# A change to a kernel

A Trainium2 kernel in raw Bass. Each change is traced through the code before it is run; then its result is given, and at the end why.

## The inputs

From the reference program:

~~~python
D_MODEL = 1024
BATCH = 1
SEQ = 512
DEPTH = 1
HEAD_DIM = 64
RWKV_HEADS = 16
RWKV_DIM = RWKV_HEADS * HEAD_DIM
DECAY_LORA = 64
AAA_LORA = 64
GATE_LORA = 160
GN_EPS = HEAD_DIM * 1e-5
RWKV_IN = 3 * RWKV_DIM + DECAY_LORA + AAA_LORA + GATE_LORA
DIL_GROUPS = ((128, 1), (512, 4), (2048, 16))
HEADS_PER_GROUP = 4
ATTN_HEADS = 3 * HEADS_PER_GROUP
ATTN_DIM = ATTN_HEADS * HEAD_DIM
ATTN_OUT_DIM = HEADS_PER_GROUP * HEAD_DIM
IN_SPLITS = (RWKV_DIM, RWKV_DIM, RWKV_DIM, DECAY_LORA, AAA_LORA, GATE_LORA,
             ATTN_DIM, ATTN_DIM, ATTN_DIM, D_MODEL, D_MODEL)
N_IN = RWKV_IN + 3 * ATTN_DIM + 2 * D_MODEL
MEM_LEN = 256
XATTN_HEADS = 4
XATTN_HEAD_DIM = D_MODEL // XATTN_HEADS
FFN_DIM = 4 * D_MODEL
NORM_EPS = 1e-6
DEPTH_2 = 2
F_WIDTH = D_MODEL
F_GROUP_DIM = 128
F_GROUPS = F_WIDTH // F_GROUP_DIM
RET_HEADS = 4
RET_DK = D_MODEL // RET_HEADS
RET_DV = D_MODEL // RET_HEADS
RET_QK = RET_HEADS * RET_DK
RET_V = RET_HEADS * RET_DV
CHUNK = 128
N_MOD = 6
def setup_inputs(seed=0):
    out = dict(first_inputs(seed))
    for name, value in second_inputs(seed + 1).items():
        if name != "x":
            out[name + "_2"] = value
    return out
def setup_inputs(seed=0):
    import zlib
    import numpy as np
    out = dict(_drawn_inputs(seed))
    spreads = {}
    factors = {'norm_mix_g': 3.945,
     'w2': 3.452,
     'a0': 4.133,
     'k_k': 5.35,
     'k_a': 3.173,
     'gn_w': 8.0,
     'gn_b': 8.0,
     'norm_x_g': 8.0,
     'norm_mem_g': 8.0,
     'norm_ffn_g': 3.089,
     'norm1_g_2': 7.319,
     'norm2_g_2': 6.045,
     'conv_b_2': 6.457,
     'final_g_2': 2.843}
    for name, (base, spread) in spreads.items():
        noise = np.random.default_rng([zlib.crc32(name.encode()), seed]).standard_normal(out[name].shape)
        drawn = base * np.exp(spread * noise) if base else spread * noise
        out[name] = __import__('jax').numpy.asarray(drawn.astype(out[name].dtype))
    for name, factor in factors.items():
        out[name] = (out[name] * factor).astype(out[name].dtype)
    return out
~~~

## The kernel

This version passes the check below. Parts that the changes do not touch are left out, as marked.

~~~python
import itertools
from contextlib import ExitStack
import numpy as np
import concourse.bass as bass
from concourse import mybir
P = 128
F32 = mybir.dt.float32
F32R = mybir.dt.float32r
ALU = mybir.AluOpType
ACT = mybir.ActivationFunctionType
AX_X = mybir.AxisListType.X
D = 1024
S = 512
M = 256
KT = D // P
TC = S // P
CH = 64
NC = S // CH
PAIRS = 8
# ... lines 20 to 23 left out
LAYERS = 2
RING, RAWS = 5, 3
# ... lines 26 to 28 left out
ARENA = 20128
UNIT = 1024
ADA = 48
ADA_ROWS = 32
ADA_CHUNKS, ADA_GROUPS = D // ADA_ROWS, P // ADA_ROWS
ADA_BLOCKS = LAYERS * ADA // (KT * ADA_GROUPS)
# ... lines 35 to 45 left out
for _l in range(LAYERS):
    PARAMS += [(f"norm1_{_l}", 8), (f"norm2_{_l}", 8), (f"ada_b{_l}", ADA)]
    PARAMS += [(f"conv{_i}_{_l}", 2 * FF2) for _i in range(3)] + [(f"conv_b{_l}", 2 * FF2)]
PCOL, PTOTAL = columns(PARAMS)
TABLE = [("ident", 128), ("ones", 128), ("heads", 128), ("centre", 128), ("strict", 64), ("incl", 64), ("level", 6 * 64),
# ... lines 51 to 56 stand in the diff
class Plan:
    def __init__(self):
        self.tiles, self.stages, self.source, self.conv, self.splits, self.gates = [], {}, [], [], {}, {}
    def unit(self, *source):
        self.source.append(source)
        return len(self.source) - 1
    def plain(self, name, weight, layer, col, n, row=0, k=KT, src="A1"):
# ... lines 64 to 73 left out
    def pairs(self, name, one, other, n):
        start = len(self.tiles)
        for j in range(n):
            for weight, layer, col, src in (one, other):
# ... lines 78 to 84 stand in the diff
        at = {}
        for which, j in order:
# ... lines 87 to 93 stand in the diff
        start = len(self.tiles)
        for c0 in range(0, cols, 512):
            w = min(512, cols - c0)
            per = UNIT // w
            us = [self.unit("rows", weight, layer, per * P * q, col + c0, w, per) for q in range(KT // per)]
# ... lines 99 to 107 left out
        for t, T in enumerate(self.tiles):
# ... lines 109 to 115 left out
        self.splits[name] = (len(self.conv), len(self.conv) + n)
# ... lines 117 to 119 left out
        self.splits[name] = (len(self.conv), len(self.conv) + 2 * KT)
# ... lines 121 to 123 left out
def make_plan():
# ... lines 125 to 156 left out
    before = "x_out"
    for c, (a, n) in enumerate(chunks_of(FF1)):
        p.plain(f"up{c}", "ffn_w1", 0, P * a, n)
        p.split(f"hidden{c}", "A2", n, before)
        p.plain(f"down{c}", "ffn_w2", 0, 0, 8, row=P * a, k=n, src="A2")
        before = f"down{c}"
    for l in range(LAYERS):
# ... lines 164 to 170 stand in the diff
            if h % 2 == 0:
                p.token_major(f"ret_v{l}_{h}", "w_in_2", l, 3072 + 256 * h, 512, TC)
            p.plain(f"ret_g{l}_{h}", "w_in_2", l, 4096 + 256 * h, 2)
        p.split(f"ret{l}", "A2", 8, f"fourier_out{l}")
# ... lines 175 to 178 left out
        before = f"ret_out{l}"
# ... lines 180 to 186 left out
def build_program(nc, plan, ap, out):
    tiles, stages, conv, splits = plan.tiles, plan.stages, plan.conv, plan.splits
    n_units = len(plan.source)
    last_block = {}
    for t, T in enumerate(tiles):
# ... lines 192 to 196 left out
        if i == len(tiles[t]["blocks"]) - 1:
            UNIT_FREE[u] = ("tile_done", t + 1)
# ... lines 199 to 202 left out
    with ctx:
# ... lines 204 to 206 left out
        def sem(name):
            if name not in sems:
                sems[name] = ctx.enter_context(nc.semaphore(name))
            return sems[name]
        w_raw = sb("w_raw", [P, RAWS, UNIT])
        w_hi = sb("w_hi", [P, RING, UNIT], F32R)
        w_lo = sb("w_lo", [P, RING, UNIT], F32R)
        with nc.sbuf_tensor("arena2", [P, 2 * KT * S], F32) as arena2:
            pass
        acts = {"A2": sb("act2", [P, 2, KT, S], F32R), "A1": sb("act1", [P, 2, KT, S], F32R)}
        with nc.sbuf_tensor("relu", [P, 2, S], F32) as RELU:
            pass
        acts["YA"] = sb("act_attn", [P, 2, 2, S], F32R)
        params = sb("params", [P, PTOTAL])
        table = sb("table", [P, TTOTAL])
        tmp = sb("tmp", [P, 2, S])
        with nc.sbuf_tensor("squares_r", [P, TC, 256], F32R) as squares_r:
# ... lines 224 to 229 left out
        with nc.sbuf_tensor("arena_r", [P, ARENA], F32R) as arena_r:
            pass
        arena = sb("arena", [P, ARENA])
        psum = ctx.enter_context(nc.psum_tensor("bank", [P, 8, 512], F32))
        banks = [psum[:, i, :] for i in range(8)]
        free_at = [0]
        def take(*shape):
            n = 1
            for x in shape:
                n *= x
            a = arena[:, free_at[0]:free_at[0] + n]
            free_at[0] += n
            assert free_at[0] <= ARENA, (free_at[0], ARENA)
            if len(shape) == 2:
                return a.rearrange("p (a b) -> p a b", b=shape[1])
            if len(shape) == 3:
                return a.rearrange("p (a b c) -> p a b c", b=shape[1], c=shape[2])
            return a
# ... lines 248 to 255 left out
        MERGED = take(KT, S)
        gate_buf = take(2, S)
        base = free_at[0]
        free_at[0] = 0
        RAW = take(2, 520)
# ... lines 261 to 266 left out
        DIFF, RK, CS = square_sum[:], squares[:, 0, :], squares[:, 1, :]
# ... lines 268 to 283 left out
        arena, free_at[0] = arena2, 0
# ... lines 285 to 287 left out
        free_at[0] = 5 * KT * S // 4 + 3 * S
        YT, YSQ, BO1 = (take(S) for _ in range(3))
        arena = main_arena
# ... lines 291 to 294 left out
        free_at[0] = ATT_AT
        QK = take(12, S)
        VT = take(TC, 768)
        PT = take(2 * 1280)
# ... lines 299 to 301 left out
        free_at[0] = GATES_AT
# ... lines 303 to 305 left out
        free_at[0] = base
# ... lines 307 to 319 left out
        free_at[0] = base
# ... lines 321 to 324 left out
        free_at[0] = base
        DFT = take(DFT_COLS)
# ... lines 327 to 329 left out
        HAS_SINE = DFT[:, 896:897]
        UF = take(2, S)
# ... lines 332 to 341 stand in the diff
        RET_AT = free_at[0]
# ... lines 343 to 358 left out
        RP_HI = acts["A2"][:, :, KT - 2:KT, :]
        free_at[0] = base
        FRAW = take(2, 528)
        CONV = take(2, 2, S)
# ... lines 363 to 371 left out
        spare = small[:, 4 * ADA - 1:4 * ADA]
# ... lines 373 to 379 left out
        def bank_of(t):
            return tiles[t]["bank"]
        def evacuated(eng, t):
            eng.wait_ge(sem(f"bank_free{bank_of(t)}"), tiles[t]["use"])
# ... lines 384 to 402 left out
        def units_until(end):
            at = {}
            for j, t in enumerate(NOW[0] + NOW[1]):
                for i, (u, _, _) in enumerate(tiles[t]["blocks"]):
                    at[u] = KT * j + i
            return max([min(at)] + [u + RING for u in at if at[u] <= end])
        assert sum(map(sum, SLOTS)) == KT * (len(NOW[0]) + len(NOW[1])) and sum(map(sum, SLOTS[:TC])) == KT * len(NOW[0])
        def tile_done(eng, t):
# ... lines 411 to 422 stand in the diff
                 ("tA", "a"), ("D5", "v"), ("tB", "a"), ("X5", "a"), ("TAX", "a"), ("N", "v"), ("RM", "v"),
# ... lines 424 to 434 left out
        def made(eng, name, p):
# ... lines 436 to 504 left out
            return RING - 1 - tiles[t1]["blocks"][-1][0] + tiles[t0]["blocks"][0][0]
# ... lines 506 to 525 left out
        def _(sp):
            first_up = min(u for u, _, _ in tiles[stages["up0"][0]]["blocks"])
            for u in range(n_units):
                n = u - first_up - 3 - ADA_LATE
                for i in (ada_units(n) if 0 <= n < ADA_SPAN else ()):
# ... lines 531 to 534 left out
                    sp.dma_start(ADA_W[:, i % 4, :], ap["ada"][i]).then_inc(sem(f"ada_landed{i % 4}"), 16)
# ... lines 536 to 543 left out
                if u == 0:
                    sp.dma_start(params[:, 0:KT], ap["params"][:, 0:KT]).then_inc(sem("ld_gain"), 16)
                sp.dma_start(w_raw[:, k, :], ap["weights"][u]).then_inc(sem(f"w_landed{k}"), 16)
# ... lines 547 to 549 left out
                if u == 2:
                    sp.dma_start(table[:, 0:256], ap["table"][:, 0:256]).then_inc(sem("ld_table"), 16)
                    sp.dma_start(params[:, KT:PTOTAL], ap["params"][:, KT:PTOTAL]).then_inc(sem("ld_params"), 16)
# ... lines 553 to 559 left out
        def _(pool):
            done = [0]
            def low_weights(end):
                for u in range(done[0], min(end, n_units)):
# ... lines 564 to 566 left out
                    pool.wait_ge(sem("w_high" if u else "first_high"), u + 1)
                    if u >= RING:
                        unit_free(pool, u - RING)
                    for c in range(0, UNIT, UNIT // 4):
# ... lines 571 to 577 stand in the diff
                    ins.then_inc(sem("w_low"), 1)
                done[0] = max(done[0], min(end, n_units))
# ... lines 580 to 585 left out
                low_weights(max(u for u, _, _ in tiles[t]["blocks"]) + 1 + ahead if t is not None else AHEAD)
# ... lines 587 to 597 left out
        def _(pe):
            seen = {"low": 0, "weights": 0}
            def tile(t, first_conv, n=S, only=None, half=None, norm=None, scaled=True, inside=None):
                T = tiles[t]
# ... lines 602 to 608 left out
                dst = banks[bank_of(t)]
                for i, (u, col, k) in enumerate(T["blocks"]):
# ... lines 611 to 617 left out
                    made = first_conv + late + k + 1
                    if not scaled:
                        pe.wait_ge(sem("x_low"), k + 1)
                    elif made > seen["low"]:
                        pe.wait_ge(sem("low_done"), made)
# ... lines 623 to 625 left out
                    if T["rows"]:
                        w = T["width"]
                        xs = [src[:, q, k, T["token"] * P:(T["token"] + 1) * P] for q in range(2)]
                        wh, wl = w_hi[:, s, col:col + w], w_lo[:, s, col:col + w]
# ... lines 630 to 633 left out
                    else:
                        wh, wl = w_hi[:, s, col:col + P], w_lo[:, s, col:col + P]
                        xh, xl = src[:, 0, k, cols], src[:, 1, k, cols]
# ... lines 637 to 641 left out
                        mm = nc.tensor.matmul(o, wl, xh, start=False, stop=last)
                    if last_block[u] == (t, i) and not last and half != 0:
                        mm.then_inc(sem("unit_used"), 1)
                if last and half != 0:
# ... lines 646 to 651 stand in the diff
                pe.wait_ge(sem("sq_used"), s)
                if requests[0]:
# ... lines 654 to 716 left out
                n = len(tiles[t1 - 3]["blocks"])
# ... lines 718 to 762 left out
                for k in range(len(tiles[ts[0]]["blocks"]) if ts else 0):
# ... lines 764 to 774 left out
            def gate_tile(name, split, j, blocks=range(KT)):
                for k in blocks:
# ... lines 777 to 783 stand in the diff
            q0, n_mix = stages["qk0"][0], splits["n_mix"][0]
# ... lines 785 to 810 left out
            def scores(it):
                m, c = it // TC, it % TC
                if it == 0:
                    all_evacuated(pe, "v0")
                    pe.wait_ge(sem("low_done"), splits["n_mix"][1])
# ... lines 816 to 844 left out
                    pe.wait_ge(sem("tmp_ready"), splits["y_attn"][0] + 1)
# ... lines 846 to 984 left out
            pe.wait_ge(sem("tmp_ready"), splits["y_attn"][0] + 2)
# ... lines 986 to 1195 left out
                    pe.wait_ge(sem("tmp_ready"), splits["x_o"][0] + 2 * hd)
# ... lines 1197 to 1245 left out
            for l in range(LAYERS):
# ... lines 1247 to 1265 left out
                def fourier_tokens(p):
                    n = KT // 2 * l + p
# ... lines 1268 to 1275 stand in the diff
                    for r in range(2):
                        nc.tensor.matmul(o[:, 4 - 2 * r:256:4], PF[:, 2 * r + 1, p, :], QUARTER_SIN[r], start=True, stop=True)
# ... lines 1278 to 1280 left out
                    mm.then_inc(sem("f_made"), 1)
# ... lines 1282 to 1334 left out
                        pe.wait_ge(sem("tmp_ready"), splits[f"ret{l}"][0] + 2 * hd)
# ... lines 1336 to 1378 left out
        def _(act):
            ahead = [0]
            counts = {}
            def done(ins, signal, wait=False):
                counts[signal] = counts.get(signal, 0) + 1
                ins.then_inc(sem(signal), 1)
                if wait:
                    act.wait_ge(sem(signal), counts[signal])
            def follow(t):
                T = tiles[t]
                again = T["rows"] and tiles[t + 1]["blocks"][0][0] == T["blocks"][0][0]
                last = min(max(u for u, _, _ in T["blocks"]) + (0 if again else 3), n_units - 1)
                if t == len(tiles) - 1:
                    last = n_units - 1
                cast_to(last)
# ... lines 1394 to 1403 stand in the diff
                    follow(t)
                tile_done(act, t)
                nc.scalar.activation(dst, banks[bank_of(t)][:, 0:n], func, scale=scale).then_inc(
                    sem(f"bank_free{bank_of(t)}"), 1)
            def take_high(t, dst, n=S, scale=1.0):
                if not tiles[t]["rows"]:
                    follow(t)
                tile_done(act, t)
                nc.scalar.activation(dst, banks[bank_of(t)][:, 0:n], ACT.Copy, scale=scale).then_inc(sem("xa_high"), 1)
            def high(q, shift=None, src=None):
                buf, j, free_after, cols = conv[q]
                act.wait_ge(sem("tmp_ready"), q + 1)
                if free_after:
                    tile_done(act, free_after - 1)
                if splits["n_mem"][0] <= q < splits["n_mem"][1]:
                    cols = slice(0, M)
                o, x = acts[buf][:, 0, j, cols], split_source(q, cols) if src is None else src
                ins = nc.scalar.copy(o, x) if shift is None else nc.scalar.activation(o, x, ACT.Identity, bias=shift)
                ins.then_inc(sem("high_done"), 1)
            def take_together(ts, take, ahead):
                us = sorted({u for t in ts for u, _, _ in tiles[t]["blocks"]})
# ... lines 1425 to 1429 left out
                    cast_to(max(u for t in range(stages[name][0], stages[name][0] + count) for u, _, _ in tiles[t]["blocks"]))
# ... lines 1431 to 1465 left out
                    cast_to(tiles[t0 + KT - 1]["blocks"][-1][0])
# ... lines 1467 to 1493 left out
                    nc.scalar.copy(w_hi[:, 0, UNIT // 2:UNIT], w_raw[:, 0, UNIT // 2:UNIT]).then_inc(sem("w_high"), 1)
# ... lines 1495 to 1516 left out
            act.dma_start(LW_DA, ap["lora_w"][0, :, 0, :]).then_inc(sem("lw_landed"), 16)
            act.dma_start(LW_G, ap["lora_w"][0, :, 1:3, :]).then_inc(sem("lw_g_landed"), 16)
# ... lines 1519 to 1526 left out
                        if tiles[t]["rows"]:
# ... lines 1528 to 1606 left out
            for p in range(PAIRS):
# ... lines 1608 to 1613 left out
                    act.dma_start(LW_DA, ap["lora_w"][p + 1, :, 0, :]).then_inc(sem("lw_landed"), 16)
# ... lines 1615 to 1636 left out
                def gate(i):
                    j, t = gates[i]
                    take_tile(t, GATES[:, j, :], func=ACT.Sigmoid)
# ... lines 1640 to 1669 left out
                if p:
                    side_made(act, "zg", p - 1)
                    nc.scalar.copy(GATE, banks[7][:]).then_inc(sem("side_emptied"), 1)
# ... lines 1673 to 1677 left out
                if p:
                    act.wait_ge(sem("gate_weights_low"), p)
                    act.dma_start(LW_G, ap["lora_w"][p, :, 1:3, :]).then_inc(sem("lw_g_landed"), 16)
# ... lines 1681 to 1704 left out
            for j, t in enumerate(range(*stages["gate_r"])):
                evacuated(act, stages["attn_out"][0] + j)
                take_tile(t, GATES[:, j, :], func=ACT.Sigmoid)
# ... lines 1708 to 1716 stand in the diff
                    tile_done(act, t)
                    nc.scalar.activation(gate_buf[:, i % 2, :], banks[bank_of(t)][:], ACT.Sigmoid).then_inc(
                        sem(f"bank_free{bank_of(t)}"), 1)
                    counts["gate_ready"] = i + 1
                    follow(t + 1)
# ... lines 1722 to 1742 left out
            def take_memory(t):
                T = tiles[t]
                take_high(t, VM_HI[:, T["token"], T["col"]:T["col"] + T["width"]], T["width"])
            t0, t1 = stages["mem_v"]
            cast_to(tiles[t0]["blocks"][-1][0])
# ... lines 1748 to 1784 left out
            for j in range(KT):
# ... lines 1786 to 1789 left out
                nc.scalar.activation(acts["A1"][:, 0, j, :], H[:, j, :], ACT.Identity, scale=prm("g_ffn", j)).then_inc(
                    sem("high_done"), 1)
                square("ffn", j, H[:, j, :])
            cast_opening("up0", 5)
            for c, _ in enumerate(chunks_of(FF1)):
                q = splits[f"hidden{c}"][0]
                t0, t1 = stages[f"up{c}"]
                for t in range(t0, t1):
# ... lines 1798 to 1800 left out
                    act.wait_ge(sem("low_done"), q + t - t0 - 1)
                    nc.scalar.activation(tmp[:, (q + t - t0) % 2, :], RELU[:, i % 2, :], ACT.Square).then_inc(
                        sem("tmp_ready"), 1)
# ... lines 1804 to 1806 left out
                else:
                    for t in range(*stages[f"down{c}"]):
# ... lines 1809 to 1814 stand in the diff
                    nc.scalar.copy(square_sum[:], banks[6][:]).then_inc(sem("residual_copied"), 1)
                t0 = stages[f"fourier_in{l}"][0]
                for j in range(KT + 2):
                    if j < KT:
                        if KT * l + j >= 2:
                            act.wait_ge(sem("f_folded"), KT * l + j - 1)
                        take_tile(t0 + j, UF[:, j % 2, :])
                    if 1 <= j <= KT:
                        g = KT * l + j - 1
                        act.wait_ge(sem("f_feat"), g + 1)
# ... lines 1825 to 1854 stand in the diff
                    t0 = stages[f"ret_v{l}_{hd}"][0]
                    last = tiles[t0]["blocks"][-1][0]
                    for t in range(t0, t0 + TC):
# ... lines 1858 to 1860 left out
                        for i, values in enumerate((RV, RV_NEXT)):
                            src, shift = banks[bank_of(t)][:, 256 * i:256 * (i + 1)], ret_shift[:, TC * i + c:TC * i + c + 1]
                            done(nc.scalar.activation(values[:, c, :], src, ACT.Copy, scale=-1.0 / 256, accum_out=shift),
                                 "ret_meant", wait=True)
                            ins = nc.scalar.activation(values[:, c, :], src, ACT.Identity, bias=shift)
                        ins.then_inc(sem(f"bank_free{bank_of(t)}"), 1)
# ... lines 1867 to 1874 left out
                for hd in range(XH):
# ... lines 1876 to 1879 left out
                    if hd == 0:
                        act.wait_ge(sem("gate_used"), counts["gate_ready"])
# ... lines 1882 to 1888 left out
                        cast_to(tiles[stages[f"ret_v{l}_0"][0]]["blocks"][-1][0])
                        rotated_high(0, 1, RK_HI, RKY)
                        take_values(0)
                    for t in range(*stages[f"ret_g{l}_{hd}"]):
                        i = t - stages[f"ret_g{l}_{hd}"][0]
                        if n:
                            act.wait_ge(sem("tmp_ready"), splits[f"ret{l}"][0] + 2 * hd)
# ... lines 1896 to 1913 left out
                            cast_to(tiles[stages[f"ret_v{l}_{hd + 1}"][0]]["blocks"][-1][0])
# ... lines 1915 to 1963 left out
        def _(dve):
            counts = {}
            V_ = nc.vector
            def do(ins, signal="vector_step", value=None):
                if value is None:
                    value = counts[signal] = counts.get(signal, 0) + 1
                ins.then_inc(sem(signal), 1)
                dve.wait_ge(sem(signal), value)
            def take_tile(t, make_op):
                tile_done(dve, t)
                do(make_op(banks[bank_of(t)]), f"bank_free{bank_of(t)}", tiles[t]["use"])
# ... lines 1975 to 1982 left out
            def low(q, shift=None, src=None):
                buf, j, _, cols = conv[q]
                if splits["n_mem"][0] <= q < splits["n_mem"][1]:
                    cols = slice(0, M)
                dve.wait_ge(sem("high_done"), q + 1)
                o, h = acts[buf][:, 1, j, cols], acts[buf][:, 0, j, cols].bitcast(F32)
                x = split_source(q, cols) if src is None else src
                if shift is None:
                    do(V_.tensor_tensor(o, x, h, ALU.subtract), "low_done")
                else:
                    do(V_.scalar_tensor_tensor(o, x, shift, h, ALU.add, ALU.subtract), "low_done")
            def low_weights(u):
                k = u % RING
                dve.wait_ge(sem("w_high"), u + 1)
# ... lines 1997 to 2070 left out
                do(ins, *((f"bank_free{bank_of(t)}", tiles[t]["use"]) if h else ("half_taken", half_tile(name, j) + 1)))
# ... lines 2072 to 2137 left out
                do(V_.scalar_tensor_tensor(acts["A2"][:, 1, j, :], H[:, j, :], prm("g_mix", j),
                                           acts["A2"][:, 0, j, :].bitcast(F32), ALU.mult, ALU.subtract), "x_low")
# ... lines 2140 to 2222 left out
                    do(V_.tensor_copy(tmp[:, q_attn % 2, :], banks[7][:]), "tmp_ready")
# ... lines 2224 to 2227 left out
            do(V_.tensor_copy(tmp[:, (q_attn + 1) % 2, :], banks[7][:]), "tmp_ready")
# ... lines 2229 to 2469 left out
                    do(V_.tensor_copy(tmp[:, (q + j) % 2, :], YB[:, j, :]), "tmp_ready")
# ... lines 2471 to 2475 left out
            def gate():
                i = counts["gates"] = counts.get("gates", -1) + 1
                return gate_buf[:, i % 2, :]
            def gated_pairs(name, first, j0=0, j1=KT):
                for j in range(j0, j1):
                    g = gate()
                    evacuated(dve, plan.gates[name][0][j])
                    dst = MERGED[:, j, :] if first else g
                    take_tile(plan.gates[name][1][j], lambda b: V_.tensor_tensor(dst, g, b[:], ALU.mult))
                    if first:
                        do(V_.memset(spare, 0.0), "gate_used")
                    else:
                        do(V_.tensor_tensor(MERGED[:, j, :], MERGED[:, j, :], g, ALU.add), "gate_used")
                        do(V_.memset(spare, 0.0), "tmp_ready")
# ... lines 2490 to 2493 left out
                do(V_.tensor_tensor(tmp[:, (q + j) % 2, :], MERGED[:, j, :], GATES[:, j, :], ALU.add), "tmp_ready")
# ... lines 2495 to 2514 left out
                cols = slice(tiles[t]["col"], tiles[t]["col"] + S)
# ... lines 2516 to 2558 left out
                    do(V_.tensor_copy(tmp[:, q % 2, :], banks[6 + d][:]), "tmp_ready")
# ... lines 2560 to 2563 left out
                dve.wait_ge(sem("high_done"), splits["n_ffn"][0] + j + 1)
                do(V_.scalar_tensor_tensor(acts["A1"][:, 1, j, :], H[:, j, :], prm("g_ffn", j),
                                           acts["A1"][:, 0, j, :].bitcast(F32), ALU.mult, ALU.subtract), "low_done")
# ... lines 2567 to 2593 left out
            for c, _ in enumerate(chunks_of(FF1)):
# ... lines 2595 to 2601 left out
                def behind(j):
                    modulate(16 * c + 8 + j)
                    l = 16 * c + 8 + j - (ADA_SPAN + ADA_LATE + 2)
                    if 0 <= l < LAYERS:
                        dve.wait_ge(sem("ada_summed"), ADA_BLOCKS)
                        do(V_.tensor_tensor(mods[:, ADA * l:ADA * (l + 1)], banks[6][:, ADA * l:ADA * (l + 1)],
                                            prm(f"ada_b{l}", 0, ADA), ALU.add))
                        for i in range(2):
                            do(V_.scalar_tensor_tensor(scaled[:, 16 * l + 8 * i:16 * l + 8 * i + 8],
                                                       mods[:, ADA * l + 24 * i + 8:ADA * l + 24 * i + 16], 1.0,
                                                       prm(f"norm{i + 1}_{l}", 0, 8), ALU.add, ALU.mult))
                    if l == LAYERS:
                        do(V_.tensor_tensor(both_gains, scaled[:, 0:KT], prm("g_final", 0, KT), ALU.mult))
# ... lines 2615 to 2620 left out
            for l in range(LAYERS):
# ... lines 2622 to 2630 left out
                def fold(j):
# ... lines 2632 to 2635 left out
                    u, o = UF[:, j % 2, :], FOLDED[:, j % 2, :]
                    do(V_.tensor_tensor(HALF_SUM, u[:, 0:256], u[:, 256:512], ALU.add))
# ... lines 2638 to 2652 stand in the diff
                        if l == 0:
                            dve.wait_ge(sem("residual_copied"), 1)
# ... lines 2655 to 2669 stand in the diff
                    tile_done(dve, t0 + 1)
                    do(V_.tensor_tensor(ROT[:, 0, :], b0[:], COS, ALU.mult))
                    do(V_.tensor_tensor(ROT[:, 1, :], b1[:], SIN, ALU.mult))
                    do(V_.tensor_tensor(dst[:, 0, :], ROT[:, 0, :], ROT[:, 1, :], ALU.subtract))
# ... lines 2674 to 2721 left out
                        do(V_.tensor_tensor(tmp[:, q % 2, :], RY[:, d, :], banks[6][:], ALU.mult), "tmp_ready")
# ... lines 2723 to 2736 left out
                    def gated(j, d):
                        i = FF2 * l + a + j
                        for half in range(2):
                            evacuated(dve, t0 + 2 * j + half)
                            raw, o, col = FRAW[:, half, :], CONV[:, i % 2, half, :], FF2 * half + a + j
                            do(V_.tensor_scalar(o, raw[:, 7:7 + S], prm(f"conv0_{l}", col), prm(f"conv_b{l}", col),
                                                ALU.mult, ALU.add))
                            do(V_.scalar_tensor_tensor(o, raw[:, 8:8 + S], prm(f"conv1_{l}", col), o, ALU.mult, ALU.add))
                            do(V_.scalar_tensor_tensor(o, raw[:, 9:9 + S], prm(f"conv2_{l}", col), o, ALU.mult, ALU.add),
                               "conv_done")
                        dve.wait_ge(sem("gelu"), i + 1)
                        do(V_.tensor_tensor(d, CONV[:, i % 2, 0, :], CONV[:, i % 2, 1, :], ALU.mult), "tmp_ready")
# ... lines 2749 to 2809 left out
    return dict(table=table, dist=dist, dft=np.concatenate(dft, 1).astype(f), rotary=rotary,
                strips=np.stack(strips).astype(f))
def feature_major(a):
    return a.T.reshape(-1, P, a.shape[0]).transpose(1, 0, 2)
# ... lines 2814 to 2817 left out
def lay_out(inputs, plan):
# ... lines 2819 to 2825 left out
    group = [np.arange(P) + P * (2 * g + half) for half in range(2) for g in range(3)]
    q, v = np.concatenate(group), np.concatenate(group) + 1536
    order = np.concatenate([q[0:384], q[0:384] + 768, q[384:], q[384:] + 768, v])
    names["w_in_attn"] = w_in[:, :, 3360 + order]
# ... lines 2830 to 2835 stand in the diff
        if src[0] == "blocks":
            _, name, layer, row, col, k, b0, n = src
# ... lines 2838 to 2841 left out
        elif src[0] == "rows":
            _, name, layer, row, col, w, per = src
# ... lines 2844 to 2846 left out
    ada = x["ada_w_2"].reshape(LAYERS, ADA_CHUNKS, ADA_ROWS, ADA * P).transpose(1, 2, 0, 3)
    ada = ada.reshape(ADA_CHUNKS, ADA_ROWS, ADA_BLOCKS, ADA_GROUPS, UNIT).transpose(2, 0, 3, 1, 4)
    ada = ada.reshape(LAYERS * ADA, P, UNIT)
    w2, a2, g2 = x["w2"][0], x["a2"][0], x["g2"][0]
    lora = np.zeros((PAIRS, P, 4, P), f)
    for p in range(PAIRS):
        c = slice(P * p, P * (p + 1))
        lora[p, 0:64, 0], lora[p, 64:128, 0] = w2[:, c], a2[:, c]
        lora[p, :, 1], lora[p, 0:96, 2] = g2[0:128, c], np.tile(g2[128:160, c], (3, 1))
# ... lines 2856 to 2859 left out
    for l in range(LAYERS):
        vec[f"norm1_{l}"], vec[f"norm2_{l}"] = x["norm1_g_2"][l], x["norm2_g_2"][l]
        vec[f"ada_b{l}"], vec[f"conv_b{l}"] = x["ada_b_2"][l], x["conv_b_2"][l]
# ... lines 2863 to 2869 stand in the diff
def kernel(**inputs):
    import concourse.bacc as bacc
    from concourse.bass_utils import run_bass_kernel_spmd
    plan = make_plan()
    arrays = lay_out(inputs, plan)
# ... lines 2875 to 2882 left out
~~~

## The check

Each version is built for the chip and then run in the instruction-level simulator with its race detector on. The run must end, and the outputs must be finite and agree with the reference within bounds. A version can fail by a data race, a semaphore race, a deadlock, NaN or inf, wrong values, a read of memory that it has not written, or a refusal by the build. The simulator fills memory that was never written with NaN and refuses most reads of bytes that still belong to an earlier tile. The race detector takes semaphore waits and drains, with what follows from them, as order. Queue order serves between TensorE's matmuls and transposes, except in the row-tile case below; on another engine it does not order a compute instruction's write after an earlier compute instruction's read, whatever the distance. It also counts as data races, when nothing orders them, two engines on one PSUM bank and 32-partition quadrant, reads included; two matmuls from different row tiles of one tiling mode into one bank and quadrant; and two Pool instructions in which different Q7 cores both read or both write the same 16 partitions, the cores being counted from each operand's start partition. A wait on an engine's compute instruction covers its earlier compute instructions. Most reads of SBUF or PSUM bytes last written under another tensor's name are refused, padding included.

## Change 1, to the kernel above

~~~diff
--- before.py
+++ after.py
@@ -51,6 +51,7 @@
          ("ident_c", 64), ("reset", 512), ("quads", ADA_GROUPS)]
 TCOL, TTOTAL = columns(TABLE)
 HALF_WAVES = S // 2 + 1
+EVEN = HALF_WAVES + 1
 DFT_COLS = 7 * P + 1
 def chunks_of(n, size=8):
     return [(a, min(size, n - a)) for a in range(0, n, size)]
@@ -78,7 +79,7 @@
                 u = self.unit("blocks", weight, layer, 0, col + P * j, KT, 0, KT)
                 self.tiles.append(dict(blocks=[(u, P * i, i) for i in range(KT)], src=src, rows=False))
         self.stages[name] = (start, len(self.tiles))
-    def gated(self, name, gate, other, n):
+    def gated(self, name, gate, other, n, parts=False):
         start, order = len(self.tiles), [(0, 0), (0, 1)]
         for j in range(n):
             order += [(1, j)] + ([(0, j + 2)] if j + 2 < n else [])
@@ -87,7 +88,8 @@
             weight, layer, col, src = (gate, other)[which]
             u = self.unit("blocks", weight, layer, 0, col + P * j, KT, 0, KT)
             at[which, j] = len(self.tiles)
-            self.tiles.append(dict(blocks=[(u, P * i, i) for i in range(KT)], src=src, rows=False))
+            order_in = range(KT) if which == 0 or not parts else [i + KT // 2 * h for i in range(KT // 2) for h in range(2)]
+            self.tiles.append(dict(blocks=[(u, P * i, i) for i in order_in], src=src, rows=False))
         self.stages[name] = (start, len(self.tiles))
         self.gates[name] = [at[0, j] for j in range(n)], [at[1, j] for j in range(n)]
     def token_major(self, name, weight, layer, col, cols, token_tiles, src="A1"):
@@ -164,7 +166,7 @@
         p.split_halves(f"n1_{l}", "A1", "up3" if l == 0 else f"ff_in{l - 1}_2")
         p.plain(f"fourier_in{l}", "w_in_2", l, 0, 8)
         p.split(f"fourier{l}", "A2", 8, before)
-        p.gated(f"fourier_out{l}", ("w_in_2", l, 5120, "A1"), ("w_fourier_2", l, 0, "A2"), 8)
+        p.gated(f"fourier_out{l}", ("w_in_2", l, 5120, "A1"), ("w_fourier_2", l, 0, "A2"), 8, parts=True)
         for h in range(XH):
             p.plain(f"ret_q{l}_{h}", "w_in_2", l, 1024 + 256 * h, 2)
             p.plain(f"ret_k{l}_{h}", "w_in_2", l, 2048 + 256 * h, 2)
@@ -332,10 +334,14 @@
         FOLDED = take(2, S)
         HALF_SUM = take(256)
         PF = take(2 * TC, KT // 2, P)
-        MIRRORED = take(KT // 2, S)
-        SINES = take(HALF_WAVES)
-        NYQUIST = take(S)
-        assert free_at[0] <= base + 4 * UNIT + ADA * P
+        W_SUMS = take(2, UNIT)
+        NYQUIST_AT = free_at[0]
+        take(EVEN)
+        NYQUIST_W_AT = free_at[0]
+        take(UNIT)
+        NYQUIST, NYQUIST_W = arena_r[:, NYQUIST_AT:NYQUIST_AT + EVEN], arena_r[:, NYQUIST_W_AT:NYQUIST_W_AT + UNIT]
+        spectrum, spectrum32 = acts["A2"], arena2[:].rearrange("p (q k s) -> p q k s", q=2, k=KT)
+        nyquist_raw = tmp[:].rearrange("p a s -> p (a s)")
         free_at[0] = base
         COS = reset
         SIN = take(S)
@@ -411,12 +417,18 @@
             eng.wait_ge(sem("tile_done"), t + 1)
         VALUE_UNITS = [b[0] for b in tiles[stages["mem_v"][0]]["blocks"][::2]] + [
             b[0] for b in tiles[stages["mem_v"][0] + 2]["blocks"][::2]]
+        FOURIER_TILES = [t for l in range(LAYERS) for t in plan.gates[f"fourier_out{l}"][1]]
+        FOURIER_UNITS = [tiles[t]["blocks"][0][0] for t in FOURIER_TILES]
         BY_VECTOR = [VALUE_UNITS[3], VALUE_UNITS[6], tiles[stages["x_q"][0] + 1]["blocks"][0][0]]
         def low_made(eng, u):
             if u in BY_VECTOR:
                 eng.wait_ge(sem("w_low_vector"), BY_VECTOR.index(u) + 1)
             else:
                 eng.wait_ge(sem("w_low"), u + 1 - sum(1 for v in BY_VECTOR if v <= u))
+        def weights_of(u):
+            if u in FOURIER_UNITS:
+                return W_SUMS[:, FOURIER_UNITS.index(u) % 2, :]
+            return w_raw[:, u % RAWS, :]
         STEPS = [("aB", "v"), ("bM", "v"), ("X0", "a"), ("P1", "v"), ("kM", "v"), ("D1", "v"), ("tV", "a"),
                  ("P2", "v"), ("X1", "a"), ("zz", "a"), ("D2", "v"), ("X2", "a"), ("P3", "v"), ("D3", "v"),
                  ("tK", "a"), ("P4", "v"), ("X3", "a"), ("D4", "v"), ("Z", "a"), ("X4", "a"), ("P5", "v"),
@@ -571,7 +583,7 @@
                         if u == 0 and c == UNIT // 2:
                             pool.wait_ge(sem("w_high"), 1)
                         cols = slice(c, c + UNIT // 4)
-                        ins = nc.gpsimd.tensor_tensor(w_lo[:, k, cols], w_raw[:, u % RAWS, cols], w_hi[:, k, cols].bitcast(F32),
+                        ins = nc.gpsimd.tensor_tensor(w_lo[:, k, cols], weights_of(u)[:, cols], w_hi[:, k, cols].bitcast(F32),
                                                       ALU.subtract)
                         if u < 2 and c < UNIT - UNIT // 4:
                             ins.then_inc(sem("first_low"), 1)
@@ -646,6 +658,30 @@
                     mm.then_inc(sem("tile_done"), 1)
                 elif last and norm:
                     mm.then_inc(sem("half_done"), 1)
+            def fourier_tile(i):
+                t, (l, j) = FOURIER_TILES[i], divmod(i, KT)
+                T, even, odd = tiles[FOURIER_TILES[i]], banks[bank_of(FOURIER_TILES[i])], banks[5 + i % 2]
+                evacuated(pe, T["previous"])
+                if i >= 2:
+                    evacuated(pe, FOURIER_TILES[i - 2])
+                for n, (u, col, k) in enumerate(T["blocks"]):
+                    if u + 1 > seen["weights"]:
+                        low_made(pe, u)
+                        seen["weights"] = u + 1
+                    made = splits[f"fourier{l}"][0] + n + 1
+                    if made > seen["low"]:
+                        pe.wait_ge(sem("low_done"), made)
+                        seen["low"] = made
+                    s, o = u % RING, (odd if k >= KT // 2 else even)[:, 0:EVEN]
+                    wh, wl = w_hi[:, s, col:col + P], w_lo[:, s, col:col + P]
+                    xh, xl = spectrum[:, 0, k, 0:EVEN], spectrum[:, 1, k, 0:EVEN]
+                    nc.tensor.matmul(o, wh, xh, start=n < 2, stop=False)
+                    nc.tensor.matmul(o, wh, xl, start=False, stop=False)
+                    nc.tensor.matmul(o, wl, xh, start=False, stop=k == KT - 1)
+                if j == 0:
+                    pe.wait_ge(sem("f_rows"), l + 1)
+                nc.tensor.matmul(even[:, 0:EVEN], NYQUIST_W[:, P * j:P * (j + 1)], NYQUIST, start=False, stop=True).then_inc(
+                    sem("tile_done"), 1)
             requests = [0]
             def sum_last(name, n=S):
                 s = squares_before(name) + KT - 1
@@ -777,7 +813,10 @@
                     tile(plan.gates[name][0][j], splits[split][0], only=k)
             def gated_stage(name, one, other, done=0):
                 for t in range(stages[name][0] + done, stages[name][1]):
-                    tile(t, splits[one if t in plan.gates[name][0] else other][0])
+                    if t in FOURIER_TILES:
+                        fourier_tile(FOURIER_TILES.index(t))
+                    else:
+                        tile(t, splits[one if t in plan.gates[name][0] else other][0])
             pe.wait_ge(sem("warm_ready"), 1)
             for _ in range(3):
                 nc.tensor.matmul(banks[7][:], tmp[:, 0, 0:P], tmp[:, 0, :], start=True, stop=True)
@@ -1268,8 +1307,8 @@
                     pe.wait_ge(sem("f_features"), 2 * n + 2)
                     if n == 0:
                         pe.wait_ge(sem("residual_copied"), 1)
-                    if n >= 2:
-                        pe.wait_ge(sem("f_unfolded"), n - 1)
+                    if p >= 2:
+                        pe.wait_ge(sem("low_done"), splits[f"fourier{l}"][0] + 2 * (p - 1))
                     b = banks[6 + p % 2]
                     cosines(b, lambda i: PF[:, i, p, :])
                     o = b[:, HALF_WAVES - 1:512]
@@ -1394,10 +1433,13 @@
             def cast_to(last):
                 while ahead[0] <= last:
                     u, k = ahead[0], ahead[0] % RING
-                    act.wait_ge(sem(f"w_landed{u % RAWS}"), 16 * (u // RAWS + 1))
+                    if u in FOURIER_UNITS:
+                        act.wait_ge(sem("w_summed"), FOURIER_UNITS.index(u) + 1)
+                    else:
+                        act.wait_ge(sem(f"w_landed{u % RAWS}"), 16 * (u // RAWS + 1))
                     if u >= RING:
                         unit_free(act, u - RING)
-                    nc.scalar.copy(w_hi[:, k, :], w_raw[:, u % RAWS, :]).then_inc(sem("w_high"), 1)
+                    nc.scalar.copy(w_hi[:, k, :], weights_of(u)).then_inc(sem("w_high"), 1)
                     ahead[0] += 1
             def take_tile(t, dst, n=S, func=ACT.Copy, scale=1.0, b0=0):
                 if t not in NOW[0] and t not in NOW[1] and not tiles[t]["rows"]:
@@ -1708,9 +1750,10 @@
                 high(q + j)
             act.dma_start(MEM, ap["mem"]).then_inc(sem("ld_mem"), 16)
             act.dma_start(H, ap["x"]).then_inc(sem("ld_x"), 16)
-            def gates(t_gates):
-                for t in t_gates:
+            def gates(t_gates, behind=lambda j: None):
+                for j, t in enumerate(t_gates):
                     i = counts.get("gate_ready", 0)
+                    behind(j - 2)
                     if i >= 2:
                         act.wait_ge(sem("gate_used"), i - 1)
                     follow(t)
@@ -1809,6 +1852,8 @@
                         follow(t)
             for l in range(LAYERS):
                 act.dma_start(DFT, ap["dft"]).then_inc(sem("fourier_tables"), 16)
+                act.wait_ge(sem("low_done"), splits[f"n1_{l}"][0])
+                act.dma_start(nyquist_raw, ap["nyquist_w"][l]).then_inc(sem("ld_nyquist"), 16)
                 high_halves(f"n1_{l}", f"n1_{l}" if l else "final", f"fourier_in{l}", shifts_of(l, 0))
                 if l == 0:
                     act.wait_ge(sem("residual_spread"), 1)
@@ -1825,30 +1870,28 @@
                         p, i = divmod(j - 1, 2)
                         done(nc.scalar.copy(PF[:, :, p, CH * i:CH * (i + 1)],
                                             banks[4 + i][:].rearrange("p (c f) -> p c f", f=CH)), "f_features")
+                    if j >= 3 and j % 2:
+                        p = (j - 3) // 2
+                        act.wait_ge(sem("f_made"), KT // 2 * l + p + 1)
+                        b = banks[6 + p % 2]
+                        nc.scalar.copy(spectrum[:, 0, p, 0:EVEN], b[:, 0:EVEN]).then_inc(sem("high_done"), 1)
+                        nc.scalar.activation(spectrum[:, 0, KT // 2 + p, 1:S // 2], b[:, HALF_WAVES:S], ACT.Copy,
+                                             scale=HAS_SINE).then_inc(sem("high_done"), 1)
                     if j >= KT:
                         follow(plan.gates[f"fourier_out{l}"][0][j - KT])
-                    if j >= 3 and j % 2:
-                        p = (j - 3) // 2
-                        n = KT // 2 * l + p
-                        act.wait_ge(sem("f_made"), n + 1)
-                        if n:
-                            act.wait_ge(sem("f_unfolded"), n)
-                        done(nc.scalar.activation(SINES[:, 1:256], banks[6 + p % 2][:, HALF_WAVES:512], ACT.Copy,
-                                                  scale=HAS_SINE), "f_sines")
-                    if j >= 4 and j % 2 == 0:
-                        high(splits[f"fourier{l}"][0] + (j - 4) // 2)
+                    if j == 4:
+                        act.wait_ge(sem("ld_nyquist"), 16 * (l + 1))
+                        done(nc.scalar.copy(NYQUIST_W, nyquist_raw), "f_rows_rounded")
                 act.wait_ge(sem("f_nyquist"), l + 1)
-                nc.scalar.copy(NYQUIST[0:KT, HALF_WAVES:S], banks[4][0:KT, 255:0:-1])
-                done(nc.scalar.copy(NYQUIST[0:KT, 0:HALF_WAVES], banks[4][0:KT, 0:HALF_WAVES]), "f_last_rows", wait=True)
-                high(splits[f"fourier{l}"][0] + 3)
-                act.wait_ge(sem("f_unfolded"), KT // 2 * (l + 1))
-                for i in range(2):
-                    act.dma_start(MIRRORED[CH * i:CH * i + 1, :, :], NYQUIST[i:KT:2, :]).then_inc(
-                        sem("f_rows_placed"), 16)
-                act.wait_ge(sem("f_rows_placed"), 32 * (l + 1))
-                for p in range(KT // 2):
-                    high(splits[f"fourier{l}"][0] + 4 + p, src=MIRRORED[:, p, :])
-                gates(plan.gates[f"fourier_out{l}"][0])
+                for i in (0, 2):
+                    done(nc.scalar.copy(NYQUIST[32 * i:32 * i + KT, :], banks[4][0:KT, 0:EVEN]), "f_rows_high")
+                def odd_copy(j):
+                    if j >= 0:
+                        tile_done(act, FOURIER_TILES[KT * l + j])
+                        done(nc.scalar.copy(UF[:, j % 2, 0:HALF_WAVES], banks[5 + j % 2][:, 0:HALF_WAVES]), "odd_copied")
+                gates(plan.gates[f"fourier_out{l}"][0], odd_copy)
+                odd_copy(KT - 2)
+                odd_copy(KT - 1)
                 def take_values(hd):
                     if XH * l + hd:
                         act.wait_ge(sem("ret_y"), 2 * (XH * l + hd))
@@ -2638,15 +2681,27 @@
                     do(V_.tensor_tensor(o[:, 256:512], u[:, 0:256], u[:, 256:512], ALU.subtract))
                     do(V_.tensor_tensor(o[:, 0:P], HALF_SUM[:, 0:P], HALF_SUM[:, P:256], ALU.add))
                     do(V_.tensor_tensor(o[:, P:256], HALF_SUM[:, 0:P], HALF_SUM[:, P:256], ALU.subtract), "f_folded")
-                def unfold(p):
-                    q = splits[f"fourier{l}"][0] + p
-                    b, d, m = banks[6 + p % 2][:, 0:HALF_WAVES], tmp[:, q % 2, :], MIRRORED[:, p, :]
-                    dve.wait_ge(sem("f_sines"), KT // 2 * l + p + 1)
-                    do(V_.tensor_tensor(m[:, 0:HALF_WAVES], b, SINES, ALU.subtract))
-                    do(V_.tensor_tensor(d[:, 0:HALF_WAVES], b, SINES, ALU.add))
-                    do(V_.tensor_copy(d[:, HALF_WAVES:S], m[:, 255:0:-1]), "tmp_ready")
-                    do(V_.tensor_copy(m[:, HALF_WAVES:S], d[:, 255:0:-1]), "f_unfolded")
-                do(V_.memset(SINES, 0.0))
+                def low_spectrum(p):
+                    q, b = splits[f"fourier{l}"][0] + 2 * p, banks[6 + p % 2]
+                    dve.wait_ge(sem("high_done"), q + 2)
+                    do(V_.tensor_tensor(spectrum[:, 1, p, 0:EVEN], b[:, 0:EVEN], spectrum[:, 0, p, 0:EVEN].bitcast(F32),
+                                        ALU.subtract), "low_done")
+                    odd = spectrum[:, :, KT // 2 + p, 1:S // 2]
+                    do(V_.scalar_tensor_tensor(odd[:, 1, :], b[:, HALF_WAVES:S], HAS_SINE, odd[:, 0, :].bitcast(F32),
+                                               ALU.mult, ALU.subtract), "low_done")
+                def weight_sums(j):
+                    i = KT * l + j
+                    u = FOURIER_UNITS[i]
+                    dve.wait_ge(sem(f"w_landed{u % RAWS}"), 16 * (u // RAWS + 1))
+                    if i >= 2:
+                        low_made(dve, FOURIER_UNITS[i - 2])
+                    raw, h = w_raw[:, u % RAWS, :], UNIT // 2
+                    do(V_.tensor_tensor(W_SUMS[:, i % 2, 0:h], raw[:, 0:h], raw[:, h:UNIT], ALU.add))
+                    do(V_.tensor_tensor(W_SUMS[:, i % 2, h:UNIT], raw[:, 0:h], raw[:, h:UNIT], ALU.subtract), "w_summed")
+                odds = spectrum32[:, :, KT // 2:KT, :]
+                do(V_.memset(odds[:, :, :, 0:1], 0.0))
+                do(V_.memset(odds[:, :, :, S // 2:EVEN], 0.0))
+                do(V_.memset(arena[:, NYQUIST_AT:NYQUIST_AT + EVEN], 0.0))
                 for j in range(KT + 2):
                     if j < KT:
                         fold(j)
@@ -2655,15 +2710,31 @@
                             do(V_.scalar_tensor_tensor(H[:, j, :], H[:, j, :], prm("g_final", j), square_sum[:], ALU.mult,
                                                        ALU.mult))
                     if j >= 3 and j % 2:
-                        unfold((j - 3) // 2)
-                    if j >= 4 and j % 2 == 0:
-                        low(splits[f"fourier{l}"][0] + (j - 4) // 2)
-                for p in range(KT // 2):
-                    do(V_.memset(spare, 0.0), "tmp_ready")
-                low(splits[f"fourier{l}"][0] + 3)
-                for p in range(KT // 2):
-                    low(splits[f"fourier{l}"][0] + 4 + p, src=MIRRORED[:, p, :])
-                gated_pairs(f"fourier_out{l}", True)
+                        low_spectrum((j - 3) // 2)
+                    if j == KT:
+                        rows = slice(64, 96)
+                        dve.wait_ge(sem("f_rows_rounded"), l + 1)
+                        do(V_.tensor_tensor(NYQUIST_W[rows, :], nyquist_raw[rows, :], NYQUIST_W[rows, :].bitcast(F32),
+                                            ALU.subtract))
+                        weight_sums(0)
+                        weight_sums(1)
+                V_.memset(spare, 0.0).then_inc(sem("tmp_ready"), KT)
+                counts["tmp_ready"] += KT
+                dve.wait_ge(sem("tmp_ready"), counts["tmp_ready"])
+                dve.wait_ge(sem("f_rows_high"), 2 * (l + 1))
+                do(V_.tensor_tensor(NYQUIST[32:32 + KT, :], banks[4][0:KT, 0:EVEN], NYQUIST[0:KT, :].bitcast(F32),
+                                    ALU.subtract), "f_rows")
+                for j in range(KT):
+                    g, dst, t = gate(), MERGED[:, j, :], FOURIER_TILES[KT * l + j]
+                    even, odd = banks[bank_of(t)], UF[:, j % 2, :]
+                    dve.wait_ge(sem("odd_copied"), KT * l + j + 1)
+                    do(V_.tensor_tensor(dst[:, 0:HALF_WAVES], even[:, 0:HALF_WAVES], odd[:, 0:HALF_WAVES], ALU.add))
+                    do(V_.tensor_tensor(dst[:, HALF_WAVES:S], even[:, 255:0:-1], odd[:, 255:0:-1], ALU.subtract),
+                       f"bank_free{bank_of(t)}", tiles[t]["use"])
+                    evacuated(dve, plan.gates[f"fourier_out{l}"][0][j])
+                    do(V_.tensor_tensor(dst, dst, g, ALU.mult), "gate_used")
+                    if j + 2 < KT:
+                        weight_sums(j + 2)
                 def rotate(hd, what, dst):
                     t0 = stages[f"ret_{what}{l}_{hd}"][0]
                     b0, b1 = banks[bank_of(t0)], banks[bank_of(t0 + 1)]
@@ -2830,6 +2901,10 @@
     first = np.concatenate([P * g + np.arange(CH) for g in range(KT)])
     second = np.concatenate([P * g + np.append(CH, P - np.arange(1, CH)) for g in range(KT)])
     names["w_fourier_2"] = x["w_fourier_2"][:, np.concatenate([first, second]), :]
+    names["w_fourier_2"][:, KT * CH + CH * np.arange(KT), :] = 0
+    nyquist = np.zeros((LAYERS, P, UNIT), x["w_fourier_2"].dtype)
+    for i in range(3):
+        nyquist[:, 32 * i:32 * i + KT, :] = x["w_fourier_2"][:, P * np.arange(KT) + CH, :]
     f = np.float32
     weights = np.zeros((len(plan.source), P, UNIT), f)
     for u, src in enumerate(plan.source):
@@ -2863,7 +2938,7 @@
         for i in range(3):
             vec[f"conv{i}_{l}"] = x["conv_w_2"][l, i]
     params = np.concatenate([vec[n].reshape(-1, P).T for n, _ in PARAMS], 1)
-    arrays = dict(weights=weights, ada=ada, lora_w=lora, params=params, x=feature_major(x["x"][0]),
+    arrays = dict(weights=weights, ada=ada, lora_w=lora, nyquist_w=nyquist.astype(f), params=params, x=feature_major(x["x"][0]),
                   mem=feature_major(x["mem"][0]))
     arrays.update(constant_arrays())
     return {k: np.ascontiguousarray(v) for k, v in arrays.items()}
~~~

### Trace

1. The diff in order, without judgement.
 - `EVEN = HALF_WAVES + 1`: HALF_WAVES is 257, so EVEN is 258.
 - `gated(..., parts=True)`: block order of the eight Fourier output tiles per layer becomes 0,4,1,5,2,6,3,7.
 - Arena layout: MIRRORED, SINES and the old NYQUIST go. `W_SUMS`, `NYQUIST` and `NYQUIST_W` come (the last two as `arena_r` views). `spectrum` is act2, `spectrum32` is arena2, `nyquist_raw` is tmp.
 - `FOURIER_TILES`, `FOURIER_UNITS`, `weights_of`: units whose raw weights are replaced by W_SUMS; Pool's subtract uses it.
 - `fourier_tile`: PE, banks 5 and 6 for the odd half, semaphores low_done, f_rows, tile_done; `gated_stage` calls it.
 - `fourier_tokens`: waits on low_done in place of f_unfolded.
 - ACT: cast_to waits w_summed; `gates` gets `behind`; a DMA to tmp; spectrum copies; Nyquist rows; odd_copy.
 - DVE: low_spectrum, weight_sums, three memsets, f_rows, the combine loop.
 - Host: Nyquist rows of the weights moved into `nyquist_w`.

2. Space and shapes. The removed takes are 2048+257+512 = 2817 columns and the new ones 2048+258+1024 = 3330, a growth of 513 columns inside ARENA, which `take` asserts; the totals before this point are left out. `nyquist_raw` is [128, 1024], equal to UNIT. `even[:, 255:0:-1]` has 255 columns, and so does `dst[:, 257:512]`. Each output bank holds 258 fp32, below 512. These close.

3. Does the unit ring deadlock? Units of a stage run g0, g1, o0, g2, o1, g3, o2 at offsets 0 to 6. At j=8 ACT runs `follow` on g0 and casts through offset 3, which needs w_summed 1 for o0. DVE at j=8 first waits `f_rows_rounded`, made by ACT at j=4, then runs weight_sums(0). Offset 2 can land once the last fourier_in unit's raw slot is free. weight_sums(1) needs offset 4, hence the raw slot of offset 1, which ACT casts before it reaches o0. At j=9 ACT casts offset 4, after w_summed 2. In the combine loop weight_sums(2) follows trip 0; ACT needs it for offset 6 in gate 2, after odd_copy(0), which trip 0 needs. In gate 3 the cast reaches offset 8, needing trip 1, whose odd_copy(1) was issued at the head of gate 3. The last copies, 6 and 7, follow the gate loop, and gate 7 waits only for gate_used 6 of its layer. No cycle shows; SP's and Pool's waits are partly left out.

4. W_SUMS reuse. Slot i%2 is rewritten after `low_made(dve, FOURIER_UNITS[i - 2])`. Pool's subtract itself waits `w_high` at u+1, so that wait covers the ACT read as well. Closed by those two waits.

5. UF reuse. odd_copy(2) overwrites what trip 0 reads. It runs at the head of gate 4, after gate 3 waited `gate_used` for two trips, so trip 0 is complete. odd_copy(7) overwrites slot 1 of trip 5; gate 7 waited for six trips, 0 to 5. Closed.

6. PSUM. Odd bank 5+i%2 is reused at i only after `evacuated(pe, FOURIER_TILES[i - 2])`, whose increment follows `odd_copied`. At i=0, bank 5's feature copies are all covered by the `f_features` wait of `fourier_tokens(3)`, which PE has passed. At i=1, bank 6 was last read by low_spectrum(2). The low_done waits include it. In `fourier_tokens`, p=2 waits for base+2 and p=3 for base+4, exactly the two lows of p-2. ACT reads those banks before high_done, and low_spectrum waits q+2. `start=n < 2` opens one group in each of two different banks, so neither first_mm clears the other. Even banks' numbers come from tile fields left out.

7. Counts. Each p gives two high_done and two low_done, eight per layer, matching the eight conv entries of `split`. PE's `made = base + n + 1` with order 0,4,1,5 matches even p, odd p. tmp_ready gains KT in one memset, and the wait matches. The f_rows_high count is 2 per layer, and f_rows one.

8. The numerics. With w0,w1 the two halves, the sums unit holds w0+w1 in blocks 0 to 3 and w0-w1 in blocks 4 to 7, consistent with even plus odd for the first half and minus for the mirrored half. NYQUIST_W row groups 0 and 32 hold high weights, 64 the low part; NYQUIST groups 0 and 64 hold the high rows, 32 the low part: three products. The remaining weight rows are zero on the host, so their NYQUIST rows must be finite, which the memset provides.

9. Who writes every byte of the new matmul operands, and under which name? `fourier_tile` reads `xh, xl = spectrum[:, 0, k, 0:EVEN], spectrum[:, 1, k, 0:EVEN]`, and `spectrum` is `acts["A2"]`, the tensor act2. For k < 4 ACT writes columns 0:258 of half 0 and DVE the same of half 1, both under act2. For k >= 4 ACT writes only `spectrum[:, 0, KT // 2 + p, 1:S // 2]`, columns 1 to 255, and DVE the same columns of half 1. Columns 0, 256 and 257 come from `V_.memset(odds[:, :, :, 0:1], 0.0)` and `V_.memset(odds[:, :, :, S // 2:EVEN], 0.0)`.

10. Those memsets go through `odds = spectrum32[:, :, KT // 2:KT, :]`, and `spectrum32` is `arena2[:].rearrange(...)`. arena2 is a separate tensor, opened and closed with `pass` just before act2 is allocated; the layout is meant to give both the same bytes. Does anything rewrite these columns under act2 between the memset and the matmul? In the layer's loop the printed act2 writers are the spectrum copies and low_spectrum, both limited to columns 1:256 for the odd half. The old `high`/`low` calls that covered all 512 columns of A2 are removed. So column 0 of block 4 is last written under arena2 and is read under act2. The check refuses exactly such a read.

11. The same holds for the Nyquist operand. `V_.memset(arena[:, NYQUIST_AT:NYQUIST_AT + EVEN], 0.0)` writes 128 partitions under arena. ACT and DVE then write only partitions 0:8, 64:72 and 32:40 under arena_r. The matmul reads all 128 partitions of `NYQUIST`, an `arena_r` view, so partitions 8:32 and others are last written as arena. By contrast `NYQUIST_W` is wholly written by the ACT copy under arena_r before its DVE update, and is sound. W_SUMS is written and read as arena.

12. Could ordering be the earlier trouble? The memsets are each followed by a wait on DVE and precede low_spectrum's low_done increments, which PE waits for. The zero bytes are therefore ordered before the matmul; it is the name, not the order, that fails. The tmp DMA waits low_done at n1's start; the split source lines are left out.

13. Weighing. Schedules, banks, rings and counts close as far as printed. The odd spectrum columns are met on every schedule: `fourier_tile(0)`, n=1, k=4 of layer 0 reads column 0 of act2 written as arena2. The Nyquist read follows at the end of that same tile. The forecast is a refused read of bytes that belong to another tensor; the doubt left is whether the simulator treats these deliberate aliases more leniently than the check states.

Verdict before the run: it reads memory that it has not written, or goes out of bounds (chance of passing: 20 in 100).

### Result

The version deadlocked.

~~~text
DeadlockException: Deadlock detected!
simulate(): machine quiescent with 5 timeline(s) still parked — deadlock:
  Core 0: ACT waits for DVE, DVE waits for ACT.
  Core 0: ACT is stuck at I-24619 (EventSemaphore, just before kernel.py:1442): w_summed (Sem232) is 0 and must be >= 1. DVE I-30055 (TensorTensor, kernel.py:2700) would add 1, but comes 14 instructions after I-30032, where DVE is stuck; 15 more instructions would add to it.
  Core 0: DVE is stuck at I-30032 (EventSemaphore, just before kernel.py:2680): bank_free3 (Sem141) is 51 and must be >= 52. ACT I-24622 (Activation, kernel.py:1448) would add 1, but comes 2 instructions after I-24619, where ACT is stuck; 72 more instructions would add to it.
  Core 0: SP is stuck at I-628 (DMACopy, kernel.py:558): w_low (Sem111) is 184 and must be >= 185. PL I-2371 (TensorTensor, kernel.py:586) would add 1, but comes 4 instructions after I-2367, where PL is stuck; 281 more instructions would add to it.
  Core 0: PE is stuck at I-13909 (EventSemaphore, just before kernel.py:1295): f_folded (Sem186) is 7 and must be >= 8. DVE I-30039 (TensorTensor, kernel.py:2683) would add 1, but comes 4 instructions after I-30032, where DVE is stuck; 8 more instructions would add to it.
  Core 0: PL is stuck at I-2367 (EventSemaphore, just before kernel.py:586): w_high (Sem125) is 187 and must be >= 188. ACT I-24620 (TensorCopy, kernel.py:1442) would add 1, but comes 1 instruction after I-24619, where ACT is stuck; 281 more instructions would add to it.
~~~

## Trying a fix

ACT waits for `w_summed` 1; DVE, in `fold(7)`, waits for `bank_free3` 52. `follow` casts three units past its tile. `take_tile(t0 + 7, ...)` therefore casts `o0`, the third unit after `fourier_in`, before taking tile 7. DVE makes that sum only at `j == KT`, after `fold(7)`, which needs tile 7. The new `w_summed` wait in `cast_to` closes the cycle.

The same slip recurs at the stage's end: `o7` stands at offset 15, and gate 6's `follow(t + 1)` on `o5`, offset 12, casts it. `weight_sums(7)` follows trip 5, whose `odd_copy(5)` waits until gate 7. Each sum must precede the DVE wait that needs its cast. Steps 10 and 11's zeros are also rewritten under the names that PE reads.

~~~diff
--- before.py
+++ after.py
@@ -2703,6 +2703,11 @@
                 do(V_.memset(odds[:, :, :, S // 2:EVEN], 0.0))
                 do(V_.memset(arena[:, NYQUIST_AT:NYQUIST_AT + EVEN], 0.0))
+                for cols in (slice(0, 1), slice(S // 2, EVEN)):
+                    do(V_.tensor_copy(spectrum[:, :, KT // 2:KT, cols], odds[:, :, :, cols]))
+                do(V_.tensor_copy(NYQUIST, arena[:, NYQUIST_AT:NYQUIST_AT + EVEN]))
                 for j in range(KT + 2):
                     if j < KT:
+                        if j == KT - 1:
+                            weight_sums(0)
                         fold(j)
                         if l == 0:
@@ -2717,5 +2722,4 @@
                         do(V_.tensor_tensor(NYQUIST_W[rows, :], nyquist_raw[rows, :], NYQUIST_W[rows, :].bitcast(F32),
                                             ALU.subtract))
-                        weight_sums(0)
                         weight_sums(1)
                 V_.memset(spare, 0.0).then_inc(sem("tmp_ready"), KT)
@@ -2726,4 +2730,6 @@
                                     ALU.subtract), "f_rows")
                 for j in range(KT):
+                    if j + 2 < KT:
+                        weight_sums(j + 2)
                     g, dst, t = gate(), MERGED[:, j, :], FOURIER_TILES[KT * l + j]
                     even, odd = banks[bank_of(t)], UF[:, j % 2, :]
@@ -2734,6 +2740,4 @@
                     evacuated(dve, plan.gates[f"fourier_out{l}"][0][j])
                     do(V_.tensor_tensor(dst, dst, g, ALU.mult), "gate_used")
-                    if j + 2 < KT:
-                        weight_sums(j + 2)
                 def rotate(hd, what, dst):
                     t0 = stages[f"ret_{what}{l}_{hd}"][0]
~~~

Before `fold(7)`, `weight_sums(0)` needs only the landing of `o0`, which follows the cast of the last `fourier_in` unit at ACT's `j == 4`. Trip 5's early sum needs `o5`'s low half, cast in gate 5, so gate 6 can cast `o7`. Semaphore totals stay unchanged. The copies leave the zeros under `act2` and `arena_r`. Left-out Pool and SP waits, or a data race later in the layer that the deadlock hid, remain the risk; passing is somewhat likelier than not. Chance of passing: 58 in 100.

The patched version passed the check.

The run confirms that the cycle at tile 7 is gone and that the check passes; the patched version was not run on a chip. The moves of sums 2 to 7 and the three copies were not tested alone. It cures the deadlock and keeps the change. In exchange, `fold(7)` now waits for `o0` to land, and each of trips 0 to 5 of the combine waits for the inputs of the sum made at its head.

Two sentences of the try were too wide. Each of the three copies goes through `do`, so the total of `vector_step` rises by three in each layer; the totals that other engines are shown to wait for are unchanged. In layer 1, `weight_sums(0)` also waits, through `low_made`, for the low half of layer 0's `o6`, which was due long before.

## Why change 1 failed

What decides is in-order issue: a wait placed in one engine's stream holds back everything after it there, so two engines must not each wait for a later instruction of the other. The rule comes from the simulator's deadlock message and the code's waits. Before the change, `cast_to` waited for SP's landings and freed slots, with no sum from DVE, so its lookahead could run ahead of DVE's folds.

A chip would hang too: the Trainium skill's PSUM page makes ScalarE and VectorE queues strict FIFO, and its hang guide lists unsatisfiable semaphore waits as a cause.

The trace in hindsight. Step 3 went wrong. It placed the first demand for `o0` at "At j=8 ACT runs `follow` on g0" and did not run the lookahead of the fourier_in tiles before it.

Step 3 also left out `follow(t + 1)` in `gates`, and it followed the casts no further than gate 3, whose cast in fact reaches offset 9. In gate 6 that call closes the second cycle, over `o7`. No run showed that cycle; it follows from the printed order. The patched version removes it by making sums 2 to 7 at the heads of trips 0 to 5. Step 13's claim that the rings close is therefore false for the failing version.

Steps 9 to 11 named reads last written under arena2 and arena. Under the check's stated rule those are faults, but the failing run stopped before those matmuls, so no run tested them. The patched version rewrites the zeros through `spectrum` and `NYQUIST`. Where the aliased names share bytes, as the layout is meant to make them, these copies write zeros over the same zeros, so they answer the check's rule on names and mend no fault that a chip would meet. Step 13 ranked this first because it missed the earlier stop; its "met on every schedule" is false, since the deadlock comes before `fourier_tile(0)`.

To carry over. When a prefetching cast gains a wait on another engine, run every call of the prefetch with its lookahead, including those of the stage before, and check that the producer comes, in its own engine's stream, before anything that waits, directly or through another engine, on what the prefetching engine issues after that wait.
